# A change to a kernel

A Trainium2 kernel in Tile for eight cores. Each change is traced through the code before it is run; then its result is given, and at the end why.

## The inputs

From the reference program:

~~~python
D_MODEL = 1024
BATCH = 1
SEQ = 256
DEPTH = 1
CHUNK = 64
CONV_DIM = D_MODEL // 2
CONV_WIDTH = 3
ATTN_HEADS = 8
HEAD_DIM = 64
ATTN_DIM = ATTN_HEADS * HEAD_DIM
Q_BLOCK = 128
IN_SPLITS = (CONV_DIM, CONV_DIM, CONV_DIM, ATTN_DIM, ATTN_DIM, ATTN_DIM, ATTN_HEADS, D_MODEL, D_MODEL)
IN_COLS = sum(IN_SPLITS)
N_EXPERTS = 32
TOP_K = 4
D_FF = D_MODEL
SWIGLU_ALPHA = 1.702
SWIGLU_LIMIT = 7.0
ROUTE_BLOCK = 256
RMS_EPS = 1e-5
kernel_name = "hybrid_gated_conv_fox_moe_block"
_drawn_inputs = setup_float32
def setup_float32(seed: int = 0) -> dict:
    key = jax.random.key(0)
    ks = jax.random.split(key, 16)
    f32 = jnp.float32
    nrm = lambda k, shp, s: jax.random.normal(k, shp, f32) * s
    return {
        "x": nrm(ks[0], (BATCH, SEQ, D_MODEL), 1.0),
        "g_mix": 1.0 + nrm(ks[1], (D_MODEL,), 0.02),
        "w_in": nrm(ks[2], (D_MODEL, IN_COLS), D_MODEL ** -0.5),
        "conv_w": nrm(ks[3], (CONV_WIDTH, CONV_DIM), CONV_WIDTH ** -0.5),
        "b_f": 3.0 + nrm(ks[4], (ATTN_HEADS,), 0.5),
        "w_conv_o": nrm(ks[5], (CONV_DIM, D_MODEL), CONV_DIM ** -0.5),
        "w_attn_o": nrm(ks[6], (ATTN_DIM, D_MODEL), ATTN_DIM ** -0.5),
        "w_out": nrm(ks[7], (D_MODEL, D_MODEL), D_MODEL ** -0.5),
        "g_ffn": 1.0 + nrm(ks[8], (D_MODEL,), 0.02),
        "w_router": nrm(ks[9], (D_MODEL, N_EXPERTS), D_MODEL ** -0.5),
        "b_router": nrm(ks[10], (N_EXPERTS,), 0.01),
        "w_gate_up": nrm(ks[11], (N_EXPERTS, D_MODEL, 2 * D_FF), D_MODEL ** -0.5),
        "b_gate_up": nrm(ks[12], (N_EXPERTS, 2 * D_FF), 0.01),
        "w_down": nrm(ks[13], (N_EXPERTS, D_FF, D_MODEL), D_FF ** -0.5),
        "b_down": nrm(ks[14], (N_EXPERTS, D_MODEL), 0.01),
        "g_final": 1.0 + nrm(ks[15], (D_MODEL,), 0.02),
    }
def setup_float32(seed=0):
    import zlib
    import numpy as np
    out = dict(_drawn_inputs(seed))
    spreads = {}
    factors = {'b_gate_up': 8.0, 'b_down': 8.0, 'g_final': 2.861}
    for name, (base, spread) in spreads.items():
        noise = np.random.default_rng([zlib.crc32(name.encode()), seed]).standard_normal(out[name].shape)
        drawn = base * np.exp(spread * noise) if base else spread * noise
        out[name] = __import__('jax').numpy.asarray(drawn.astype(out[name].dtype))
    for name, factor in factors.items():
        out[name] = (out[name] * factor).astype(out[name].dtype)
    return out
def setup_inputs():
    return {k: jnp.asarray(v).astype(jnp.bfloat16) for k, v in setup_float32(0).items()}
~~~

## The kernel

This version passes the check below.

~~~python
import numpy as np
import ml_dtypes
import concourse.bass as bass
import concourse.tile as tile
from concourse import mybir
ALL = ("core_a", "core_b", "hbm")
F32 = mybir.dt.float32
BF = mybir.dt.bfloat16
U32 = mybir.dt.uint32
ALU = mybir.AluOpType
AF = mybir.ActivationFunctionType
AX = mybir.AxisListType
GROUPS = [list(range(8))]
D = 1024
S = 256
NE = 4
CAP = 64
def input_shard_spec():
    return {
        "conv_w": (None, ALL),
        "b_f": (ALL,),
        "w_conv_o": (None, ALL),
        "w_attn_o": (None, ALL),
        "w_out": (None, ALL),
        "w_router": (ALL, None),
        "w_gate_up": (ALL, None, None),
        "b_gate_up": (ALL, None),
        "w_down": (ALL, None, None),
        "b_down": (ALL, None),
    }
def _constants():
    p = np.arange(128)
    ident = np.eye(128, dtype=np.float32)
    mask = np.where(p[None, :] <= p[:, None], 0.0, -1e30)
    k = np.arange(256)
    nu = np.where(p[:, None] <= k[None, :], -1.0, 0.0)
    strict = np.where(p[:, None] < p[None, :], 1.0, 0.0)
    perm = np.zeros((128, 256), np.float32)
    for pp in range(16):
        for t in range(2):
            for q in range(3):
                perm[pp * 6 + t * 3 + q, pp * 8 + t * 4 + q] = 1.0
            perm[pp * 2 + t, 128 + pp * 8 + t * 4 + 3] = 1.0
    iota = np.broadcast_to(np.arange(1.0, CAP + 1), (128, CAP))
    cbf = np.concatenate([ident, mask, nu, strict, perm, iota], axis=1).astype(ml_dtypes.bfloat16)
    blk = np.where(p[:, None] // 4 == p[None, :] // 4, 1.0 / D, 0.0)
    tab = np.zeros((8, 128, 140), np.float32)
    for r in range(8):
        tab[r, :, 0:128] = blk
        tab[r, :, 128:132] = 4 * r + np.arange(4)
        oh = ident[:, 16 * r : 16 * r + 16].astype(ml_dtypes.bfloat16)
        tab[r, :, 132:140] = np.ascontiguousarray(oh).view(np.float32)
    return cbf, tab
def kernel(tc, ins, outs):
    nc = tc.nc
    out = outs[0][:, :, :]
    ins = {k: a[tuple(slice(None) for _ in a.shape)] for k, a in ins.items()}
    v, s, g, pe, sy = nc.vector, nc.scalar, nc.gpsimd, nc.tensor, nc.sync
    cbf_np, tab_np = _constants()
    cbf_d = nc.inline_tensor(cbf_np, name="cbf")
    tab_d = nc.inline_tensor(tab_np, name="tab")
    x = ins["x"][0]
    w_in = ins["w_in"]
    SP = mybir.EngineType.SP
    with (
        tc.sbuf_pool(name="c", bufs=1) as c,
        tc.sbuf_pool(name="w", bufs=27) as wp,
        tc.sbuf_pool(name="t", bufs=2) as tp,
        tc.psum_pool(name="ps", bufs=4) as ps,
    ):
        pid = sy.partition_id()
        pid_g = g.partition_id()
        def t1(shape, dt, name):
            return c.tile(shape, dt, name=name)
        x_sb = t1([128, 2, D], BF, "x_sb")
        cbf = t1([128, 960], BF, "cbf_sb")
        bf_sb = t1([128, 1], BF, "bf_sb")
        vecs = t1([24, 128], BF, "vecs")
        wm = t1([128, 8, 648], BF, "wm")
        woc = t1([128, 8, 128], BF, "woc")
        wo = t1([128, 8, 128], BF, "wo")
        xs = t1([128, 2, 128], BF, "xs")
        wr = t1([128, 32], BF, "wr")
        br = t1([128, 32], BF, "br")
        tab = t1([128, 140], F32, "tab")
        bgu = t1([64, 128], BF, "bgu")
        bd = t1([NE, D], BF, "bd")
        gfin = t1([128, 256], BF, "gfin")
        ones = t1([128, 128], BF, "ones")
        nh = t1([128, 2], F32, "nh")
        up = t1([128, 258], F32, "up")
        sel = t1([128, 1032], BF, "sel")
        v.memset(vecs[:], 0.0)
        s.dma_start(out=vecs[0:8, :], in_=ins["g_mix"].rearrange("(k p) -> k p", p=128))
        s.dma_start(out=vecs[8:16, :], in_=ins["g_ffn"].rearrange("(k p) -> k p", p=128))
        g.dma_start(out=vecs[18:21, 64:128], in_=ins["conv_w"])
        g.dma_start(out=bf_sb[:], in_=ins["b_f"].partition_broadcast(128))
        g.dma_start(out=vecs[16:17, :], in_=ins["g_ffn"].rearrange("(k p) -> k p", p=128)[bass.ds(pid_g, 1), :])
        v.memset(ones[:], 1.0)
        v.memset(nh[:], -0.5)
        v.memset(up[64:128, 0:2], 0.0)
        v.memset(sel[:], 0.0)
        w3 = w_in.rearrange("(k p) n -> p k n", p=128)
        def win(dst, n, src, mult):
            sy.dma_start(out=wm[:, :, dst : dst + n], in_=w3[:, :, bass.ds(pid * mult + src, n)])
        with tc.manual_schedule(engines={SP}):
            sy.dma_start(out=x_sb[:], in_=x.rearrange("(p t) d -> p t d", t=2))
            sy.dma_start(out=cbf[:], in_=cbf_d[:, :])
            win(640, 1, 3072, 1)
            win(576, 64, 2560, 64)
            win(0, 64, 1536, 64)
            win(64, 64, 512, 64)
            win(128, 64, 2048, 64)
            win(192, 64, 1024, 64)
            win(256, 64, 0, 64)
            win(320, 128, 3080, 128)
            win(448, 128, 4104, 128)
            sy.dma_start(out=woc[0:64], in_=ins["w_attn_o"].rearrange("(r p) n -> p r n", p=64))
            sy.dma_start(out=woc[64:128], in_=ins["w_conv_o"].rearrange("(r p) n -> p r n", p=64))
            sy.dma_start(out=wo[:], in_=ins["w_out"].rearrange("(k p) n -> p k n", p=128))
            sy.dma_start(out=wr[:], in_=ins["w_router"])
            hist = []
            def stream(shape, src):
                wt = wp.tile([128, 2048], BF, name="wt")
                n = shape[0] * shape[1]
                dst = wt[:, 0:n].rearrange("p (k n) -> p k n", k=shape[0])
                src = src.rearrange("(k p) n -> p k n", p=128)
                cut = 2 if len(hist) < 36 else 1
                back = 4 if cut == 2 else 3
                w = shape[1] // cut
                for j in range(cut):
                    i = sy.dma_start(out=dst[:, :, j * w : j * w + w], in_=src[:, :, j * w : j * w + w])
                    if len(hist) >= back:
                        tc.add_manual_dep(
                            i.ins,
                            hist[-back].ins.name,
                            mybir.DependencyInfo(mybir.DependencyClass.Sync, mybir.DependencyReason.DATA),
                            reason="few in flight",
                        )
                    hist.append(i)
                return dst
            def load_gu(e):
                gu_t[e] = [stream((1, 2048), ins["w_gate_up"][e, k * 128 : (k + 1) * 128, :])[:, 0, :] for k in range(8)]
            def load_dn(e):
                row = {}
                if e < NE - 1:
                    for j in range(4):
                        d = stream((2, 1024), ins["w_down"][e, j * 256 : (j + 1) * 256, :])
                        for i in range(2):
                            row[2 * j + i] = d[:, i, :]
                else:
                    for c0, c1, parts in ((0, 512, (4, 4)), (512, 768, (8,)), (768, 1024, (4, 2, 2))):
                        k0 = 0
                        for n in parts:
                            d = stream((n, c1 - c0), ins["w_down"][e, k0 * 128 : (k0 + n) * 128, c0:c1])
                            for i in range(n):
                                row[k0 + i, c0] = d[:, i, :]
                            k0 += n
                dn_t[e] = row
            gu_t, dn_t = {}, {}
            load_gu(0)
            for e in range(NE):
                if e + 1 < NE:
                    load_gu(e + 1)
                load_dn(e)
        ident = cbf[:, 0:128]
        mask = cbf[:, 128:256]
        nu = cbf[:, 256:512]
        strict = cbf[:, 512:640]
        perm = cbf[:, 640:896]
        iota = cbf[:, 896:960]
        blk = tab[:, 0:128]
        ids = tab[:, 128:132]
        oh16 = tab[:, 132:140].bitcast(BF)
        def psa(shape, dt=F32):
            return ps.tile(shape, dt, tag="a", name="psa")
        def psb(shape, dt=F32):
            return ps.tile(shape, dt, tag="b", name="psb")
        junk = t1([128, D], BF, "junk")
        junk2 = t1([128, D], BF, "junk2")
        ssq = t1([128, 2], F32, "ssq")
        s.activation(ssq[:], nh[:], AF.Exp)
        s.activation(junk[:], x_sb[:, 0, :], AF.Square, accum_out=ssq[:, 0:1])
        v.tensor_tensor_reduce(junk2[:], x_sb[:, 1, :], x_sb[:, 1, :], 1.0, 0.0, ALU.mult, ALU.add, ssq[:, 1:2])
        rs1 = t1([128, 2], F32, "rs1")
        v.tensor_scalar(rs1[:], ssq[:], 1.0 / D, 1e-5, ALU.mult, ALU.add)
        g.tensor_tensor(rs1[:], rs1[:], nh[:, 0:rs1.shape[1]], ALU.pow)
        g.tensor_copy(xs[:], x_sb[:, :, bass.ds(pid_g * 128, 128)])
        g.dma_start(out=br[:], in_=ins["b_router"].partition_broadcast(128))
        g.dma_start(out=tab[:], in_=tab_d[:, :, :].rearrange("r p e -> p r e")[:, bass.ds(pid_g, 1), :].rearrange("p r e -> p (r e)"))
        g.dma_start(out=bgu[:], in_=ins["b_gate_up"].rearrange("e (m p) -> (e m) p", p=128))
        g.dma_start(out=bd[:], in_=ins["b_down"])
        g.dma_start(
            out=gfin[:],
            in_=ins["g_final"].rearrange("(q c) -> q c", q=4).unsqueeze(0).to_broadcast([32, 4, 256]),
        )
        xn = t1([128, 2, D], BF, "xn")
        for t in range(2):
            v.tensor_scalar(xn[:, t, :], x_sb[:, t, :], rs1[:, t : t + 1], None, ALU.mult)
        vtp = psa([128, 24], BF)
        pe.transpose(vtp[:], vecs[:], ident[0:24, 0:24])
        vT = t1([128, 24], F32, "vT")
        v.tensor_copy(vT[:], vtp[:])
        gmf = vT[:, 0:8]
        gff = vT[:, 8:16]
        gfsf = vT[:, 16:17]
        bff = t1([128, 1], F32, "bff")[:]
        v.tensor_copy(bff, bf_sb[:])
        cwf = vT[:, 18:21]
        hT = t1([128, 8, 256], BF, "hT")
        for k2 in range(2):
            tr = psb([128, 4, 256], BF)
            for kk in range(4):
                for t in range(2):
                    k = k2 * 4 + kk
                    pe.transpose(tr[:, kk, t * 128 : (t + 1) * 128], xn[:, t, k * 128 : (k + 1) * 128], ident)
            for kk in range(4):
                k = k2 * 4 + kk
                ho = hT[:, k, :].rearrange("q (p t) -> q t p", t=2)
                hi = tr[:, kk, :].rearrange("q (t p) -> q t p", t=2)
                if kk % 2 == 0:
                    v.tensor_scalar(ho, hi, gmf[:, k : k + 1], None, ALU.mult)
                else:
                    s.activation(ho, hi, AF.Copy, scale=gmf[:, k : k + 1])
        vf = psb([128, 2, 65])
        for t in range(2):
            for k in range(8):
                pe.matmul(vf[:, t, :], hT[:, k, t * 128 : (t + 1) * 128], wm[:, k, 576:641], start=(k == 0), stop=(k == 7))
        def proj(c0):
            o = psa([128, 256])
            for k in range(8):
                pe.matmul(o[:], wm[:, k, c0 : c0 + 128], hT[:, k, :], start=(k == 0), stop=(k == 7))
            return o
        z = t1([128, 2], F32, "z")
        v.tensor_scalar(z[:], vf[:, :, 64], bff, None, ALU.add)
        az = t1([128, 2], F32, "az")
        v.scalar_tensor_tensor(az[:], z[:], -1.0, z[:], ALU.mult, ALU.max)
        ez = t1([128, 2], F32, "ez")
        s.activation(ez[:], az[:], AF.Exp, scale=-1.0)
        lz = t1([128, 2], F32, "lz")
        s.activation(lz[:], ez[:], AF.Ln, bias=1.0)
        lf = t1([128, 2], F32, "lf")
        v.scalar_tensor_tensor(lf[:], z[:], 0.0, lz[:], ALU.min, ALU.subtract)
        lf4 = t1([128, 4], BF, "lf4")
        v.tensor_copy(lf4[:, 0:2], lf[:])
        v.tensor_tensor(lf4[:, 2:4], lf[:], lf4[:, 0:2], ALU.subtract)
        lfb = t1([128, 4, 128], BF, "lfb")
        v.tensor_copy(lfb[:], lf4[:].unsqueeze(2).to_broadcast([128, 4, 128]))
        vsb = t1([128, 2, 64], BF, "vsb")
        v.tensor_copy(vsb[:], vf[:, :, 0:64])
        qcc = proj(0)
        kcx = proj(128)
        xcb = proj(192)
        qT = t1([64, 256], BF, "qT")
        kT = t1([64, 256], BF, "kT")
        s.activation(qT[:], qcc[0:64, :], AF.Copy, scale=0.125)
        s.activation(kT[:], kcx[0:64, :], AF.Copy)
        ccs = t1([128, 256], F32, "ccs")
        s.activation(ccs[64:128, :], qcc[64:128, :], AF.Copy)
        v.tensor_tensor(up[64:128, 2:258], ccs[64:128, :], kcx[64:128, :], ALU.mult)
        a0 = t1([128, 256], F32, "a0")
        a1 = t1([128, 256], F32, "a1")
        snd1 = t1([128, 256], BF, "snd1")
        v.tensor_scalar(a0[64:128, :], up[64:128, 0:256], cwf[64:128, 0:1], None, ALU.mult)
        v.scalar_tensor_tensor(a1[64:128, :], up[64:128, 1:257], cwf[64:128, 1:2], a0[64:128, :], ALU.mult, ALU.add)
        v.scalar_tensor_tensor(a0[64:128, :], up[64:128, 2:258], cwf[64:128, 2:3], a1[64:128, :], ALU.mult, ALU.add)
        v.tensor_tensor(snd1[64:128, :], a0[64:128, :], xcb[64:128, :], ALU.mult)
        pT0 = psb([128, 2, 128], BF)
        pT1 = psb([128, 128], BF)
        pn = []
        for qt in range(2):
            nk = 128 * (qt + 1)
            sc = psb([128, nk])
            pe.matmul(sc[:], qT[:, qt * 128 : qt * 128 + 128], kT[:, 0:nk], start=True, stop=False)
            for hl in range(2):
                pe.matmul(sc[:], lfb[:, 2 * hl, :], nu[:, 0:nk], start=False, stop=False)
                if qt == 1:
                    pe.matmul(sc[:, 128:256], lfb[:, 2 * hl + 1, :], nu[:, 0:128], start=False, stop=False)
            pe.matmul(sc[:, nk - 128 : nk], ident, mask, start=False, stop=True)
            nm = t1([128, 1], F32, f"nm{qt}")
            v.reduce_max(nm[:], sc[:], axis=AX.X, negate=True)
            pr = t1([128, nk], BF, f"pr{qt}")
            sm = t1([128, 1], F32, f"sm{qt}")
            s.activation(pr[:], sc[:], AF.Exp, bias=nm[:], accum_out=sm[:])
            v.reciprocal(sm[:], sm[:])
            pnq = t1([128, nk], BF, f"pn{qt}")
            v.tensor_scalar(pnq[:], pr[:], sm[:], None, ALU.mult)
            pn.append(pnq)
            pe.transpose(pT0[:, qt, :], pnq[:, 0:128], ident)
            if qt == 1:
                pe.transpose(pT1[:], pnq[:, 128:256], ident)
        pt0 = t1([128, 256], BF, "pt0")
        pt1 = t1([128, 128], BF, "pt1")
        v.tensor_copy(pt0[:], pT0[:].rearrange("p a b -> p (a b)"))
        s.activation(pt1[:], pT1[:], AF.Copy)
        oT = psb([64, 256])
        pe.matmul(oT[:], vsb[:, 0, :], pt0[:], start=True, stop=False)
        pe.matmul(oT[:, 128:256], vsb[:, 1, :], pt1[:], start=False, stop=True)
        v.tensor_copy(snd1[0:64, :], oT[:])
        def gather8(send, recv, pat, mode):
            with tc.collective(replica_groups=GROUPS, shared_outs=[recv], sems=1) as cc:
                (sem,) = cc.sems
                inc = cc.remote_dma_broadcast_einops(recv, send, remote_sem=sem, **{mode: pat})
                cc.wait_inc(sem, inc, acquire=[recv])
        rc1 = t1([128, 8, 256], BF, "rc1")
        gather8(snd1[:], rc1[:], "R p f -> S p R f", "repeat")
        gcp = proj(320)
        gap = proj(448)
        tg = t1([128, 2, 256], F32, "tg")
        s.activation(tg[:, 0, :], gcp[:], AF.Tanh, scale=0.5)
        s.activation(tg[:, 1, :], gap[:], AF.Tanh, scale=0.5)
        v.tensor_scalar(tg[:], tg[:], 0.5, 0.5, ALU.mult, ALU.add)
        yc = psa([128, 256])
        ya = psa([128, 256])
        for r in range(8):
            pe.matmul(ya[:], woc[0:64, r, :], rc1[0:64, r, :], start=(r == 0), stop=(r == 7))
        for r in range(8):
            pe.matmul(yc[:], woc[64:128, r, :], rc1[64:128, r, :], start=(r == 0), stop=(r == 7))
        m0 = t1([128, 256], F32, "m0")
        m1 = t1([128, 256], F32, "m1")
        snd2 = t1([128, 256], BF, "snd2")
        v.tensor_tensor(m1[:], tg[:, 1, :], ya[:], ALU.mult)
        v.tensor_tensor(m0[:], tg[:, 0, :], yc[:], ALU.mult)
        v.tensor_tensor(
            snd2[:].rearrange("q (t p) -> q p t", t=2),
            m0[:].rearrange("q (p t) -> q p t", t=2),
            m1[:].rearrange("q (p t) -> q p t", t=2),
            ALU.add,
        )
        rc2 = t1([128, 8, 256], BF, "rc2")
        gather8(snd2[:], rc2[:], "R p f -> S p R f", "repeat")
        x2T = psa([128, 256])
        for t in range(2):
            pe.matmul(x2T[:, t * 128 : t * 128 + 128], xs[:, t, :], ident, start=(t == 0), stop=False)
        for r in range(8):
            pe.matmul(x2T[:], wo[:, r, :], rc2[:, r, :], start=False, stop=(r == 7))
        x2 = psa([128, 2, 128])
        pe.matmul(x2[:], ident, xs[:], start=True, stop=False)
        for r in range(8):
            for t in range(2):
                pe.matmul(x2[:, t, :], rc2[:, r, t * 128 : t * 128 + 128], wo[:, r, :], start=False, stop=(r == 7 and t == 1))
        xf = t1([128, 256], F32, "xf")
        v.tensor_scalar(xf[:], x2T[:], gfsf, None, ALU.mult)
        xhi = t1([128, 256], BF, "xhi")
        v.tensor_copy(xhi[:], xf[:])
        xlo = t1([128, 256], BF, "xlo")
        v.tensor_tensor(xlo[:], xf[:], xhi[:], ALU.subtract)
        snd3 = t1([128, 194], F32, "snd3")
        snd3b = snd3[:].bitcast(BF)
        lgp = psb([128, 2, 32])
        for t in range(2):
            pe.matmul(lgp[:, t, :], xhi[:, t * 128 : t * 128 + 128], wr[:], start=True, stop=False)
            pe.matmul(lgp[:, t, :], xlo[:, t * 128 : t * 128 + 128], wr[:], start=False, stop=True)
        for t in range(2):
            s.activation(junk[:, 0:128], x2[:, t, :], AF.Square, accum_out=snd3[:, 192 + t : 193 + t])
        s.activation(snd3b[:, 0:256], x2[:].rearrange("p a b -> p (a b)"), AF.Copy)
        v.tensor_copy(snd3[:, 128:192], lgp[:].rearrange("p a b -> p (a b)"))
        rc3 = t1([128, 8, 194], F32, "rc3")
        gather8(snd3[:], rc3[:], "R p f -> S p R f", "repeat")
        xg = rc3[:].rearrange("p r f -> p (r f)").bitcast(BF).rearrange("p (r f) -> p r f", r=8)
        rc2w = rc2[:].rearrange("p r f -> p (r f)")
        warm = psb([128, 512])
        for i in range(18):
            pe.matmul(warm[:] if i < 6 else warm[:].rearrange("p (a b) -> p a b", a=2), ident, rc2w[:, 0:512] if i < 6 else xg[:, 0:2, 0:256], start=True, stop=True)
        lg = t1([128, 66], F32, "lg")
        v.tensor_reduce(lg[:], rc3[:, :, 128:194].rearrange("p r f -> p f r"), AX.X, ALU.add)
        rst = t1([128, 2], F32, "rst")
        v.tensor_scalar(rst[:], lg[:, 64:66], 1.0 / D, 1e-5, ALU.mult, ALU.add)
        g.tensor_tensor(rst[:], rst[:], nh[:, 0:rst.shape[1]], ALU.pow)
        brf = t1([128, 32], F32, "brf")
        v.tensor_copy(brf[:], br[:])
        logit = t1([128, 2, 32], F32, "logit")
        v8 = t1([128, 2, 8], F32, "v8")
        i8 = t1([128, 2, 8], U32, "i8")
        for t in range(2):
            v.scalar_tensor_tensor(logit[:, t, :], lg[:, t * 32 : t * 32 + 32], rst[:, t : t + 1], brf[:], ALU.mult, ALU.add)
            v.max(v8[:, t, :], logit[:, t, :])
            v.max_index(i8[:, t, :], v8[:, t, :], logit[:, t, :])
        i4 = t1([128, 2, 4], F32, "i4")
        v.tensor_copy(i4[:], i8[:, :, 0:4])
        eq = t1([128, 2, NE, 4], F32, "eq")
        for t in range(2):
            v.tensor_tensor(
                eq[:, t],
                i4[:, t, :].unsqueeze(1).to_broadcast([128, NE, 4]),
                ids.unsqueeze(2).to_broadcast([128, NE, 4]),
                ALU.is_equal,
            )
        mk = t1([128, 2, NE], F32, "mk")
        v.tensor_reduce(mk[:], eq[:], AX.X, ALU.add)
        mkb = t1([128, 2, NE], BF, "mkb")
        v.tensor_copy(mkb[:], mk[:])
        pos = psb([128, 2, NE])
        pe.matmul(pos[:, 0, :], strict, mkb[:, 0, :], start=True, stop=True)
        pe.matmul(pos[:, 1, :], ones[:], mkb[:, 0, :], start=True, stop=False)
        pe.matmul(pos[:, 1, :], strict, mkb[:, 1, :], start=False, stop=True)
        posm = t1([128, 2, NE], BF, "posm")
        v.scalar_tensor_tensor(posm[:], pos[:], 1.0, mk[:], ALU.add, ALU.mult)
        hit = t1([128, 2, NE, CAP], BF, "hit")
        og = t1([128, 2, NE, CAP], BF, "og")
        for t in range(2):
            v.tensor_tensor(
                hit[:, t],
                iota.unsqueeze(1).to_broadcast([128, NE, CAP]),
                posm[:, t, :].unsqueeze(2).to_broadcast([128, NE, CAP]),
                ALU.is_equal,
            )
            v.tensor_scalar(og[:, t], hit[:, t], rst[:, t : t + 1], None, ALU.mult)
        xe = hT
        for k2 in range(4):
            gp = psa([128, 2, NE * CAP])
            for kk in range(2):
                k = 2 * k2 + kk
                for t in range(2):
                    pe.matmul(
                        gp[:, kk, :],
                        xg[:, k, t * 128 : t * 128 + 128],
                        og[:, t].rearrange("p e j -> p (e j)"),
                        start=(t == 0),
                        stop=(t == 1),
                    )
            for kk in range(2):
                k = 2 * k2 + kk
                if kk == 0:
                    v.tensor_scalar(xe[:, k, :], gp[:, kk, :], gff[:, k : k + 1], None, ALU.mult)
                else:
                    s.activation(xe[:, k, :], gp[:, kk, :], AF.Copy, scale=gff[:, k : k + 1])
        def gate_up_mm(e, mid=None):
            pg_ = psa([128, 8, CAP])
            pu_ = psa([128, 8, CAP])
            for h, o in ((0, pg_), (1, pu_)):
                pe.matmul(
                    o[:],
                    bgu[:],
                    ident[0:64, e * 16 + h * 8 : e * 16 + h * 8 + 8].unsqueeze(2).to_broadcast([64, 8, CAP]),
                    start=True,
                    stop=False,
                    skip_group_check=True,
                )
            for k in range(8):
                if k == 3 and mid is not None:
                    mid()
                for h, o in ((0, pg_), (1, pu_)):
                    for m in range(8):
                        pe.matmul(
                            o[:, m, :],
                            gu_t[e][k][:, h * 1024 + m * 128 : h * 1024 + m * 128 + 128],
                            xe[:, k, e * CAP : (e + 1) * CAP],
                            start=False,
                            stop=(k == 7 and m == 7),
                            skip_group_check=True,
                        )
            return pg_, pu_
        def swiglu(pre):
            pg_, pu_ = pre
            gg = tp.tile([128, 8, CAP], F32, name="gg")
            th = tp.tile([128, 8, CAP], F32, name="th")
            uu = tp.tile([128, 8, CAP], F32, name="uu")
            act = tp.tile([128, 8, CAP], BF, name="act")
            v.tensor_scalar(gg[:], pg_[:], 7.0, None, ALU.min)
            s.activation(th[:], gg[:], AF.Tanh, scale=0.851)
            v.tensor_scalar(uu[:], pu_[:], 7.0, -7.0, ALU.min, ALU.max)
            v.scalar_tensor_tensor(uu[:], uu[:], 1.0, gg[:], ALU.add, ALU.mult)
            v.scalar_tensor_tensor(act[:], th[:], 1.0, uu[:], ALU.add, ALU.mult)
            return act
        def gate_up(e, mid=None):
            return swiglu(gate_up_mm(e, mid))
        ys = [t1([128, D], BF, f"ys{e2}") for e2 in range(2)]
        def evac(dst, src, n):
            m = n * 7 // 16
            v.tensor_copy(dst[:, 0:m], src[:, 0:m])
            s.activation(dst[:, m:n], src[:, m:n], AF.Copy)
        def rows_of(e):
            return slice((e % 2) * 64, (e % 2) * 64 + 64)
        def down_t(e, act, c0=0, c1=D, mid=None):
            n = (c1 - c0) // 128
            yt = psa([128, n, CAP])
            for k in range(8):
                if k == 5 and mid is not None:
                    mid()
                wk = dn_t[e][k, c0] if e == NE - 1 else dn_t[e][k]
                for m in range(n):
                    pe.matmul(
                        yt[:, m, :],
                        wk[:, m * 128 : m * 128 + 128],
                        act[:, k, :],
                        start=(k == 0 and m == 0),
                        stop=(k == 7 and m == n - 1),
                        skip_group_check=True,
                    )
            ysb = tp.tile([128, 8, CAP], BF, name="ysb")
            evac(ysb[:, 0:n, :].rearrange("p m j -> p (m j)"), yt[:].rearrange("p m j -> p (m j)"), n * CAP)
            return ysb
        def turn(e, ysb, c0=0, c1=D):
            r = rows_of(e)
            yp = psa([128, c1 - c0], BF)
            for m in range((c1 - c0) // 128):
                pe.transpose(yp[r, m * 128 : m * 128 + 128], ysb[:, m, :], ident)
            evac(ys[e // 2][r, c0:c1], yp[r, :], c1 - c0)
        def down_cols(e, act, c0, c1, mid=None):
            r = rows_of(e)
            yp = psa([128, c1 - c0])
            for k in range(8):
                if k == 5 and mid is not None:
                    mid()
                pe.matmul(yp[r, :], act[:, k, :], dn_t[e][k, c0], start=(k == 0), stop=(k == 7))
            evac(ys[e // 2][r, c0:c1], yp[r, :], c1 - c0)
        def comb_piece(c0):
            if c0 == 0:
                return [(t, combA[t][:]) for t in range(2)], 512
            return [(t, (combC if c0 == 512 else combD)[:, t, :]) for t in range(2)], 256
        def combine(e2, c0):
            lst, n = comb_piece(c0)
            for t, dst in lst:
                pe.matmul(
                    dst, sT[:, e2, t, :], ys[e2][:, c0 : c0 + n], start=False, stop=(e2 == 1 and (c0 == 0 or t == 1)), skip_group_check=True
                )
        snd4 = x_sb[:].rearrange("p h (g c) -> p (h g) c", g=4)
        rc4 = [xn[0:96].rearrange("p t (q c) -> p (t q) c", q=4), rc2[0:32]]
        def exchange(i):
            src = snd4[:, 0:6, :] if i == 0 else snd4[:, 6:8, :]
            gather8(src, rc4[i], "R (S p) g c -> S (p g) R c", "rearrange")
        def fold(i):
            n = 96 if i == 0 else 32
            for r in range(8):
                pe.matmul(
                    red[:], perm[0:n, i * 128 : i * 128 + 128], rc4[i][:, r, :], start=False, stop=(i == 1 and r == 7), skip_group_check=True
                )
        v.tensor_copy(
            sel[:].rearrange("p (g x) -> p g x", x=129)[:, :, 0:128:8], oh16.unsqueeze(1).to_broadcast([128, 8, 16])
        )
        with tc.manual_schedule(engines={mybir.EngineType.PE, mybir.EngineType.DVE}):
            pre = gate_up_mm(0)
            nv = t1([128, 2], F32, "nv")
            v.tensor_scalar(nv[:], v8[:, :, 0], -1.0, None, ALU.mult)
            e4 = t1([128, 2, 4], F32, "e4")
            es = t1([128, 2], F32, "es")
            for t in range(2):
                s.activation(e4[:, t, :], v8[:, t, 0:4], AF.Exp, bias=nv[:, t : t + 1], accum_out=es[:, t : t + 1])
            v.reciprocal(es[:], es[:])
            gt = t1([128, 2, NE], F32, "gt")
            gte = t1([128, 2, NE, 4], F32, "gte")
            for t in range(2):
                v.scalar_tensor_tensor(
                    gte[:, t],
                    eq[:, t],
                    es[:, t : t + 1],
                    e4[:, t, :].unsqueeze(1).to_broadcast([128, NE, 4]),
                    ALU.mult,
                    ALU.mult,
                )
            v.tensor_reduce(gt[:], gte[:], AX.X, ALU.add)
            gtb = t1([128, 2, NE], BF, "gtb")
            v.tensor_copy(gtb[:], gt[:])
            gth = t1([128, 2, NE], F32, "gth")
            v.tensor_scalar(gth[:], gt[:], 0.5, None, ALU.mult)
            pg = t1([128, 2, NE, CAP], BF, "pg")
            for t in range(2):
                v.tensor_tensor(pg[:, t], hit[:, t], gth[:, t, :].unsqueeze(2).to_broadcast([128, NE, CAP]), ALU.mult)
            gTp = psb([NE, 2, 128], BF)
            for t in range(2):
                pe.transpose(gTp[:, t, :], gtb[:, t, :], ident)
            gT = t1([NE, 2, 128], BF, "gT")
            s.activation(gT[:], gTp[:], AF.Copy)
            sT = t1([128, 2, 2, 128], BF, "sT")
            sTp = psb([128, 2, 2, 128], BF)
            for e2 in range(2):
                for t in range(2):
                    pe.transpose(sTp[:, e2, t, :], pg[:, t, 2 * e2 : 2 * e2 + 2, :].rearrange("p e j -> p (e j)"), ident)
            s.activation(sT[:], sTp[:], AF.Copy)
            combA = [psb([128, 512]) for t in range(2)]
            combC = psb([128, 2, 256])
            combD = psb([128, 2, 256])
            for c0 in (0, 512, 768):
                lst, n = comb_piece(c0)
                for t, dst in lst:
                    pe.matmul(dst, gT[:, t, :], bd[:, c0 : c0 + n], start=(c0 == 0 or t == 0), stop=False, skip_group_check=True)
            act = {0: swiglu(pre)}
            act[1] = gate_up(1)
            y0 = down_t(0, act[0])
            act[2] = gate_up(2, lambda: turn(0, y0))
            y1 = down_t(1, act[1])
            act[3] = gate_up(3, lambda: turn(1, y1))
            for c0 in (0, 512, 768):
                combine(0, c0)
            red = psa([128, 256])
            for gi in range(8):
                t, q = gi // 4, gi % 4
                pe.matmul(
                    red[:].rearrange("p (r c) -> p r c", r=2),
                    sel[:, gi * 128 : gi * 128 + 128],
                    xg[:, 2 * q : 2 * q + 2, t * 128 : t * 128 + 128],
                    start=(gi == 0),
                    stop=False,
                    skip_group_check=True,
                )
            y2 = down_t(2, act[2])
            turn(2, y2)
            def col0():
                combine(1, 0)
                for t in range(2):
                    evac(snd4[:, 3 * t : 3 * t + 2, :].rearrange("p a b -> p (a b)"), combA[t][:], 512)
            def col2():
                combine(1, 512)
                v.tensor_copy(snd4[:, 2, :], combC[:, 0, :])
                s.activation(snd4[:, 5, :], combC[:, 1, :], AF.Copy)
                exchange(0)
            y3 = down_t(3, act[3], 0, 512)
            y3b = down_t(3, act[3], 512, 768, lambda: turn(3, y3, 0, 512))
            col0()
            turn(3, y3b, 512, 768)
            down_cols(3, act[3], 768, 1024, col2)
            combine(1, 768)
            v.tensor_copy(snd4[:, 6, :], combD[:, 0, :])
            s.activation(snd4[:, 7, :], combD[:, 1, :], AF.Copy)
            exchange(1)
            fold(0)
            fold(1)
        fs = t1([128, 1], F32, "fs")
        s.activation(junk[:, 0:256], red[:], AF.Square, accum_out=fs[:])
        rp = psa([128, 1])
        pe.matmul(rp[:], blk, fs[:], start=True, stop=True)
        rf = t1([128, 1], F32, "rf")
        v.tensor_scalar(rf[:], rp[:], 1e-5, None, ALU.add)
        g.tensor_tensor(rf[:], rf[:], nh[:, 0:rf.shape[1]], ALU.pow)
        snd5 = t1([128, 256], BF, "snd5")
        v.scalar_tensor_tensor(snd5[:], red[:], rf[:], gfin[:], ALU.mult, ALU.mult)
        rc5 = rc1
        gather8(snd5[:], rc5[:], "R p f -> S p R f", "repeat")
        sy.dma_start(out=out[0].rearrange("(s p t) (q c) -> (p t q) s c", t=2, s=8, q=4), in_=rc5[:])
~~~

## The check

Each version is built for the chip and then run in the instruction-level simulator with its race detector on. The run must end, and the outputs must be finite and agree with the reference within bounds. A version can fail by a data race, a semaphore race, a deadlock, NaN or inf, wrong values, a read of memory that it has not written, or a refusal by the build. The simulator fills memory that was never written with NaN and refuses most reads of bytes that still belong to an earlier tile. Tile gives a tile its slot at its first write; tiles of one tag take their slots in the order in which the code first writes them, while other ready work may be reordered; a deadlock over slots is found when the kernel is built.

## Change 1, to the kernel above

~~~diff
--- before.py
+++ after.py
@@ -1,3 +1,4 @@
+from contextlib import ExitStack
 import numpy as np
 import ml_dtypes
 import concourse.bass as bass
@@ -35,11 +36,11 @@
     k = np.arange(256)
     nu = np.where(p[:, None] <= k[None, :], -1.0, 0.0)
     strict = np.where(p[:, None] < p[None, :], 1.0, 0.0)
-    perm = np.zeros((128, 256), np.float32)
+    perm = np.zeros((128, 260), np.float32)
     for pp in range(16):
         for t in range(2):
-            for q in range(3):
-                perm[pp * 6 + t * 3 + q, pp * 8 + t * 4 + q] = 1.0
+            for q in range(2):
+                perm[pp * 4 + t * 2 + q, pp * 8 + t * 4 + q] = 1.0
             perm[pp * 2 + t, 128 + pp * 8 + t * 4 + 3] = 1.0
     iota = np.broadcast_to(np.arange(1.0, CAP + 1), (128, CAP))
     cbf = np.concatenate([ident, mask, nu, strict, perm, iota], axis=1).astype(ml_dtypes.bfloat16)
@@ -68,12 +69,13 @@
         tc.sbuf_pool(name="t", bufs=2) as tp,
         tc.psum_pool(name="ps", bufs=4) as ps,
     ):
+        est = ExitStack()
         pid = sy.partition_id()
         pid_g = g.partition_id()
         def t1(shape, dt, name):
             return c.tile(shape, dt, name=name)
         x_sb = t1([128, 2, D], BF, "x_sb")
-        cbf = t1([128, 960], BF, "cbf_sb")
+        cbf = t1([128, 964], BF, "cbf_sb")
         bf_sb = t1([128, 1], BF, "bf_sb")
         vecs = t1([24, 128], BF, "vecs")
         wm = t1([128, 8, 648], BF, "wm")
@@ -120,13 +122,13 @@
             sy.dma_start(out=wo[:], in_=ins["w_out"].rearrange("(k p) n -> p k n", p=128))
             sy.dma_start(out=wr[:], in_=ins["w_router"])
             hist = []
-            def stream(shape, src):
+            def stream(shape, src, last=False):
                 wt = wp.tile([128, 2048], BF, name="wt")
                 n = shape[0] * shape[1]
                 dst = wt[:, 0:n].rearrange("p (k n) -> p k n", k=shape[0])
                 src = src.rearrange("(k p) n -> p k n", p=128)
                 cut = 2 if len(hist) < 36 else 1
-                back = 4 if cut == 2 else 3
+                back = 4 if cut == 2 else 6 if last else 3
                 w = shape[1] // cut
                 for j in range(cut):
                     i = sy.dma_start(out=dst[:, :, j * w : j * w + w], in_=src[:, :, j * w : j * w + w])
@@ -152,7 +154,7 @@
                     for c0, c1, parts in ((0, 512, (4, 4)), (512, 768, (8,)), (768, 1024, (4, 2, 2))):
                         k0 = 0
                         for n in parts:
-                            d = stream((n, c1 - c0), ins["w_down"][e, k0 * 128 : (k0 + n) * 128, c0:c1])
+                            d = stream((n, c1 - c0), ins["w_down"][e, k0 * 128 : (k0 + n) * 128, c0:c1], True)
                             for i in range(n):
                                 row[k0 + i, c0] = d[:, i, :]
                             k0 += n
@@ -167,8 +169,8 @@
         mask = cbf[:, 128:256]
         nu = cbf[:, 256:512]
         strict = cbf[:, 512:640]
-        perm = cbf[:, 640:896]
-        iota = cbf[:, 896:960]
+        perm = cbf[:, 640:900]
+        iota = cbf[:, 900:964]
         blk = tab[:, 0:128]
         ids = tab[:, 128:132]
         oh16 = tab[:, 132:140].bitcast(BF)
@@ -297,13 +299,14 @@
         pe.matmul(oT[:], vsb[:, 0, :], pt0[:], start=True, stop=False)
         pe.matmul(oT[:, 128:256], vsb[:, 1, :], pt1[:], start=False, stop=True)
         v.tensor_copy(snd1[0:64, :], oT[:])
-        def gather8(send, recv, pat, mode):
-            with tc.collective(replica_groups=GROUPS, shared_outs=[recv], sems=1) as cc:
-                (sem,) = cc.sems
-                inc = cc.remote_dma_broadcast_einops(recv, send, remote_sem=sem, **{mode: pat})
-                cc.wait_inc(sem, inc, acquire=[recv])
+        def send8(cc, i, send, recv, pat, mode):
+            inc = cc.remote_dma_broadcast_einops(recv, send, remote_sem=cc.sems[i], **{mode: pat})
+            cc.wait_inc(cc.sems[i], inc, acquire=[recv])
         rc1 = t1([128, 8, 256], BF, "rc1")
-        gather8(snd1[:], rc1[:], "R p f -> S p R f", "repeat")
+        rc2 = t1([128, 8, 256], BF, "rc2")
+        rc3 = t1([128, 8, 194], F32, "rc3")
+        cc1 = est.enter_context(tc.collective(replica_groups=GROUPS, shared_outs=[rc1[:], rc2[:], rc3[:]], sems=3))
+        send8(cc1, 0, snd1[:], rc1[:], "R p f -> S p R f", "repeat")
         gcp = proj(320)
         gap = proj(448)
         tg = t1([128, 2, 256], F32, "tg")
@@ -327,8 +330,7 @@
             m1[:].rearrange("q (p t) -> q p t", t=2),
             ALU.add,
         )
-        rc2 = t1([128, 8, 256], BF, "rc2")
-        gather8(snd2[:], rc2[:], "R p f -> S p R f", "repeat")
+        send8(cc1, 1, snd2[:], rc2[:], "R p f -> S p R f", "repeat")
         x2T = psa([128, 256])
         for t in range(2):
             pe.matmul(x2T[:, t * 128 : t * 128 + 128], xs[:, t, :], ident, start=(t == 0), stop=False)
@@ -355,8 +357,8 @@
             s.activation(junk[:, 0:128], x2[:, t, :], AF.Square, accum_out=snd3[:, 192 + t : 193 + t])
         s.activation(snd3b[:, 0:256], x2[:].rearrange("p a b -> p (a b)"), AF.Copy)
         v.tensor_copy(snd3[:, 128:192], lgp[:].rearrange("p a b -> p (a b)"))
-        rc3 = t1([128, 8, 194], F32, "rc3")
-        gather8(snd3[:], rc3[:], "R p f -> S p R f", "repeat")
+        send8(cc1, 2, snd3[:], rc3[:], "R p f -> S p R f", "repeat")
+        est.close()
         xg = rc3[:].rearrange("p r f -> p (r f)").bitcast(BF).rearrange("p (r f) -> p r f", r=8)
         rc2w = rc2[:].rearrange("p r f -> p (r f)")
         warm = psb([128, 512])
@@ -501,7 +503,7 @@
             r = rows_of(e)
             yp = psa([128, c1 - c0])
             for k in range(8):
-                if k == 5 and mid is not None:
+                if k == 4 and mid is not None:
                     mid()
                 pe.matmul(yp[r, :], act[:, k, :], dn_t[e][k, c0], start=(k == 0), stop=(k == 7))
             evac(ys[e // 2][r, c0:c1], yp[r, :], c1 - c0)
@@ -516,15 +518,20 @@
                     dst, sT[:, e2, t, :], ys[e2][:, c0 : c0 + n], start=False, stop=(e2 == 1 and (c0 == 0 or t == 1)), skip_group_check=True
                 )
         snd4 = x_sb[:].rearrange("p h (g c) -> p (h g) c", g=4)
-        rc4 = [xn[0:96].rearrange("p t (q c) -> p (t q) c", q=4), rc2[0:32]]
+        cb4 = rc3[:].rearrange("p r f -> p (r f)").bitcast(BF)[:, 0:2048].rearrange("p (r c) -> p r c", r=8)
+        rc4 = [xn[0:64].rearrange("p t (q c) -> p (t q) c", q=4), rc2[0:32], cb4[0:32]]
+        rc5 = rc1
+        cc2 = est.enter_context(
+            tc.collective(replica_groups=GROUPS, shared_outs=[*rc4, rc5[0:64], rc5[64:128]], sems=5)
+        )
         def exchange(i):
-            src = snd4[:, 0:6, :] if i == 0 else snd4[:, 6:8, :]
-            gather8(src, rc4[i], "R (S p) g c -> S (p g) R c", "rearrange")
+            src = snd4[:, 0:4, :] if i == 0 else snd4[:, 2 * i + 2 : 2 * i + 4, :]
+            send8(cc2, i, src, rc4[i], "R (S p) g c -> S (p g) R c", "rearrange")
         def fold(i):
-            n = 96 if i == 0 else 32
+            r0, n, m0 = ((0, 64, 0), (0, 32, 129), (0, 32, 128))[i]
             for r in range(8):
                 pe.matmul(
-                    red[:], perm[0:n, i * 128 : i * 128 + 128], rc4[i][:, r, :], start=False, stop=(i == 1 and r == 7), skip_group_check=True
+                    red[:], perm[r0 : r0 + n, m0 : m0 + 128], rc4[i][:, r, :], start=False, stop=False, skip_group_check=True
                 )
         v.tensor_copy(
             sel[:].rearrange("p (g x) -> p g x", x=129)[:, :, 0:128:8], oh16.unsqueeze(1).to_broadcast([128, 8, 16])
@@ -595,27 +602,25 @@
                     skip_group_check=True,
                 )
             y2 = down_t(2, act[2])
-            turn(2, y2)
-            def col0():
-                combine(1, 0)
-                for t in range(2):
-                    evac(snd4[:, 3 * t : 3 * t + 2, :].rearrange("p a b -> p (a b)"), combA[t][:], 512)
-            def col2():
-                combine(1, 512)
-                v.tensor_copy(snd4[:, 2, :], combC[:, 0, :])
-                s.activation(snd4[:, 5, :], combC[:, 1, :], AF.Copy)
-                exchange(0)
-            y3 = down_t(3, act[3], 0, 512)
-            y3b = down_t(3, act[3], 512, 768, lambda: turn(3, y3, 0, 512))
-            col0()
-            turn(3, y3b, 512, 768)
-            down_cols(3, act[3], 768, 1024, col2)
+            y3 = down_t(3, act[3], 0, 512, lambda: turn(2, y2))
+            turn(3, y3, 0, 512)
+            y3b = down_t(3, act[3], 512, 768)
+            combine(1, 0)
+            for t in range(2):
+                evac(snd4[:, 2 * t : 2 * t + 2, :].rearrange("p a b -> p (a b)"), combA[t][:], 512)
+            exchange(0)
+            def last_piece(i, bank):
+                v.tensor_copy(snd4[:, 2 * i + 2, :], bank[:, 0, :])
+                s.activation(snd4[:, 2 * i + 3, :], bank[:, 1, :], AF.Copy)
+                exchange(i)
+            down_cols(3, act[3], 768, 1024, lambda: turn(3, y3b, 512, 768))
+            combine(1, 512)
+            last_piece(1, combC)
             combine(1, 768)
-            v.tensor_copy(snd4[:, 6, :], combD[:, 0, :])
-            s.activation(snd4[:, 7, :], combD[:, 1, :], AF.Copy)
-            exchange(1)
+            last_piece(2, combD)
             fold(0)
             fold(1)
+            fold(2)
         fs = t1([128, 1], F32, "fs")
         s.activation(junk[:, 0:256], red[:], AF.Square, accum_out=fs[:])
         rp = psa([128, 1])
@@ -625,6 +630,11 @@
         g.tensor_tensor(rf[:], rf[:], nh[:, 0:rf.shape[1]], ALU.pow)
         snd5 = t1([128, 256], BF, "snd5")
         v.scalar_tensor_tensor(snd5[:], red[:], rf[:], gfin[:], ALU.mult, ALU.mult)
-        rc5 = rc1
-        gather8(snd5[:], rc5[:], "R p f -> S p R f", "repeat")
-        sy.dma_start(out=out[0].rearrange("(s p t) (q c) -> (p t q) s c", t=2, s=8, q=4), in_=rc5[:])
+        ov = out[0].rearrange("(s p t) (q c) -> (p t q) s c", t=2, s=8, q=4)
+        for i, eng in enumerate((sy, s)):
+            half = slice(i * 64, i * 64 + 64)
+            send8(cc2, 3 + i, snd5[half], rc5[half], "R p f -> S p R f", "repeat")
+        est.close()
+        for i, eng in enumerate((sy, s)):
+            half = slice(i * 64, i * 64 + 64)
+            eng.dma_start(out=ov[half], in_=rc5[half])
~~~

### Trace

1. The diff, in order.
- `perm` widens to 260 columns; its first block holds 64 rows (q = 0, 1). `cbf` becomes 964 wide and `iota` moves to 900:964.
- `stream` takes `last`, and `back` becomes 6 for expert 3's down weights.
- `gather8` becomes `send8`. `cc1` covers `rc1`, `rc2`, `rc3` with 3 semaphores.
- `down_cols` calls `mid` at k == 4.
- `cc2` is entered before the expert phase, with `shared_outs=[*rc4, rc5[0:64], rc5[64:128]]` and 5 semaphores. `cb4`, a view of `rc3`, is its third receive area.
- `fold` reads three perm windows and no longer sets `stop`.
- The tail order changes, with three exchanges.
- The last gather and the store are halved, and the second store goes to the Activation queue.

2. Constants: 128+128+256+128+260+64 = 964, which matches `cbf`. First block: pp = 0, t = 1, q = 1 sets row 3, column 5; pp = 15, t = 1, q = 1 sets row 63, column 125. Last block: row pp*2+t, column 128+8pp+4t+3, at most 255. Window 129:257 puts the one at 8pp+4t+2 and window 128:256 at 8pp+4t+3; column 256 is zero. So folds 1 and 2 fill q = 2 and q = 3, and fold 0 fills q = 0, 1. The numbers close.

3. Do the sent groups match? `combA[t]` goes to groups 2t and 2t+1, so `(p g)` gives row 4p+2t+q in 64 rows. `last_piece(1, combC)` writes groups 4, 5; `last_piece(2, combD)` writes 6, 7. Each sends 16*2 = 32 rows. `xn[0:64]` viewed as (t q) c is 8 by 256, and `cb4` takes 2048 of the 3104 bf16 elements per partition. Shapes agree.

4. Is missing `stop` on `red` harmful? The first `sel` matmul has `start=(gi == 0)`, and all later ones accumulate with `skip_group_check=True`. The Trainium skill's PSUM page states that `last_mm` has no observable effect. The sums complete either way.

5. PSUM slots of tag "a" in the new tail, four of them: `red`, yt of expert 2, yt of 3, then yp of `turn(2)` at k == 5. Next, `turn(3, y3, 0, 512)` needs yt of 2, already evacuated before `turn(2)` could transpose. Then y3b's yt takes the slot of `turn(2)`'s yp, evacuated before yt of 3. `down_cols` yp takes the slot of yt of 3, freed by the evacuation that `turn(3)` itself needs, and the y3b turn at k == 4 takes the next. Each freed slot depends on earlier work only. `ysb` has two slots: y3b's waits for `turn(2)`'s transposes, which precede it on PE. No cycle appears. `ys[1]` rows 0:64 are written by `turn(2)` and rows 64:128 by `turn(3)` before `combine(1, 0)`; columns 512:768 come from the turn inside `down_cols`, before `combine(1, 512)`.

6. `stream`: the counts are 16 for expert 0's gate, 32 after expert 1's, 36 after two down streams, then single pieces. `back = 6` always finds an entry and only allows more in flight; slot reuse is a separate dependency on `wt`. This closes.

7. `cc1`: can a peer write `rc2` or `rc3` too early? Both are fresh tiles with no earlier reader, and each is read after its own `wait_inc(..., acquire=[recv])`. The three receives use semaphores 0, 1 and 2 separately, so no wait can be met by another's increment. `est.close()` comes before `cc2` is entered, and the stack is empty again then.

8. `cc2`: which of its receive areas still have readers after it is entered? A peer's remote write needs to know that this core has finished with the bytes; opening the collective with `shared_outs` is the only printed place that tells it so. Each area in turn:
- `xn`: read by the `hT` transposes, long before.
- `rc2`: read by `x2T`, `x2` and the warm matmuls through `rc2w`, all before.
- `rc1`: read by `ya` and `yc`, before.
- `rc3` through `cb4`: read by the `lg` reduction, by the warm matmuls from i = 6 on through `xg` and by the `gp` matmuls, before. But `xg` is also a view of `rc3`, and `red` is built from it after the entry, in the manual block: `xg[:, 2 * q : 2 * q + 2, t * 128 : t * 128 + 128]`, for gi = 0 to 7.

9. Do the bytes overlap? `cb4[0:32]` covers bytes 0 to 4095 on partitions 0 to 31. `xg` has 776 bytes per r. At gi = 0 the matmul reads r = 0 and 1, bytes 0:256 and 776:1032, on all 128 partitions. At gi = 2 it reads r = 4 and 5, the latter from 3880. At gi = 7 it reads r = 6 and 7 from 4912, beyond `cb4`. So q = 0, 1 and 2 overlap for both t.

10. Does another line order a peer's third exchange after those matmuls? The peer's `exchange(2)` waits for its own `combD`, a sum of its own experts. Its earlier `exchange(0)` and `exchange(1)` send its own data, and the inputs to `snd4` come from that core's `act`, `ys` and `gT`. Even if the sender waits at `wait_inc` for `exchange(0)` of all eight cores, is that enough? A receipt of this core's `exchange(0)` would follow its `red` matmuls in PE program order, since `combine(1, 0)` comes after them. That chain needs `exchange(2)`'s send to stand behind the wait of exchange 0 or 1. Its source, however, is `snd4[:, 6:8, :]`, whose data dependencies name only `combD`; which queue carries the wait and the send is not printed.

11. Correcting any comfort from step 10: even if issue order on one queue put that send after `wait_inc`, no data dependency expresses it, and only PE to evacuation to send on the slow core would carry it. Before the change, `gather8` opened a collective per exchange, so an area's release was taken at the exchange. That per-exchange release is now gone. The local `acquire=[recv]` orders only this core's later reads after the arrival; it cannot hold back a peer's write.

12. The output: rows `half` of `rc5` are acquired by semaphores 3 and 4 before their stores; 64 partitions each, contiguous `(p t q)` rows at stride 256. SP and Activation may both issue DMAs. The halves are disjoint.

13. Weighing: arithmetic, slots and semaphores hold. The risk is `cb4`: bytes released to peers when `cc2` opens, while eight later matmuls, six of them overlapping, still read them as `xg`. A leading peer's write is then unordered with those reads, which the race detector would report before any wrong value. The remaining doubt is whether the builder's ordering of waits and sends, or its treatment of the late reads, orders the two. A data race is forecast.

Verdict before the run: it fails with a data race (chance of passing: 30 in 100).

### Result

The version failed with a data race.

~~~text
concourse.bass_interp.WorkerRaceCondition: Worker process crashed during simulation: 1 (exit code 1), 2 (exit code 1), 3 (exit code 1), 4 (exit code 1), 5 (exit code 1), 6 (exit code 1), 7 (exit code 1), 8 (exit code 1)
Worker 1 raised bass_rust.RaceCondition: Multi-core race on rc3_443: prior op issued by core 0, current op issued by core 1 (detected on core 0)
WRITE(rc3_443) without proper synchronization with prior op READ(rc3_443) which is core 0 PE instruction #1710, but this WRITE is only synchronized with core 0 PE instructions through #334.
Prior Instruction I-1405 :  PE Matmult wait:S[DMAHOSTGEN0_88]>=32 out=[dt.float32@psa_1404_set:[[256, 128], [1, 256]]] in=[dt.bfloat16@rc3_443_set:[[3104, 128], [388, 2], [1, 128]], dt.bfloat16@sel_127_set:[[1032, 128], [1, 128]]] start_tensor_calc=True stop_tensor_calc=False tile_size=(128, 128) tile_position=(0, 0) ldweights=False  layer=timed_kernel
Current Instruction I-1589 :  PL RemoteDMABroadcastHostgenTriggerAnt wait:S[Activation_88]>=46 out=[dt.bfloat16@rc3_443_set:[[3104, 32], [1, 2048]]] in=[dt.bfloat16@x_sb_110_set+1536:[[2048, 128], [1, 512]]] contiguous_bytes=512 remote_sem=106 remote_sem_name=collective_5_88 local_sem_update=SyncUpdate(sync_type='semaphore', id=132, ant_name='DMAHOSTGEN3_88', update_mode='sem-add-imm', update_value=16, update_reg=None) src_stride_d=4194304 src_stride_i=262144 src_stride_j=512 dst_stride_s=512 dst_stride_i=524288 dst_stride_j=262144 dim_i=16 dim_j=2 dst_shared=False cce=0 cce_dtype=0 replica_gr [cut]
Prior Instruction Traceback:
File "kernel.py", line 596, in kernel
pe.matmul(
Current Instruction Traceback:
File "kernel.py", line 620, in kernel
last_piece(2, combD)
File "kernel.py", line 615, in
~~~

## Trying a fix

Step 8 found it. `rc3_443` is the tile under `cb4` and `xg`. I-1405, core 0's PE #1710, is the gi = 0 `red` matmul; I-1589 is core 1's `exchange(2)`. The release at the `cc2` entry covers only #334. `wm` has no later readers.

~~~diff
--- before.py
+++ after.py
@@ -519,5 +519,5 @@
                 )
         snd4 = x_sb[:].rearrange("p h (g c) -> p (h g) c", g=4)
-        cb4 = rc3[:].rearrange("p r f -> p (r f)").bitcast(BF)[:, 0:2048].rearrange("p (r c) -> p r c", r=8)
+        cb4 = wm[:].rearrange("p k n -> p (k n)")[:, 0:2048].rearrange("p (r c) -> p r c", r=8)
         rc4 = [xn[0:64].rearrange("p t (q c) -> p (t q) c", q=4), rc2[0:32], cb4[0:32]]
         rc5 = rc1
~~~

The last `wm` readers are the `vf` matmuls and the five `proj` calls, all before `cc2` is entered, so its release covers them. `wm` holds 8 * 648 = 5184 bf16 elements per partition and 2048 are taken; no tile is added. The other areas have no late readers. The remaining risk is a fault hidden behind this one, such as the missing `stop` on `red` or the halved final gather; neither looks wrong. Chance of passing: 85 in 100.

The patched version passed the check.

The patched version passes, so no further fault shows in this check, though hunks such as the missing `stop` on `red` are not proven one by one; it was not run on a chip. The release reaches the PE instructions up to #334, not #334 alone. The patch cures the fault: peers' third sends now land in bytes whose readers all precede the release. It adds no wait after the entry and gives up no part of the change; only the third area's place differs.

## Why change 1 failed

The release at a collective's entry covers only accesses traced before it. By default `wait_inc` executes nothing, so the third send stands behind no receipt of exchange 0 or 1, and `acquire=` guards only this core's own accesses. Before the change no exchange of the expert phase wrote into `rc3`: its areas were `xn[0:96]` and `rc2[0:32]`, so `xg` could be read late without any release.

On a chip only the checker objects, as far as the printed lines show: the send needs `combD`, made after all of expert 3's matmuls on the sender, and no run shows a peer lagging enough. The order was nonetheless missing, so this is likelihood from timing, not a guarantee.

The trace in hindsight. The forecast of a data race was right, and steps 8 and 9 decided it.

Step 11 names only later reads for `acquire=`, while this core's later writes of the buffer wait as well; that changes nothing here.

Step 10 left the queue open as not printed. It makes no difference which queue it is: `wait_inc` holds no engine by default, and the message shows the send on the Pool queue waiting for an Activation count. The patched version passed, and no second fault showed.

To carry over. When a collective is opened, look for every read or write of each `shared_outs` area, under any view name, that is traced after the opening and does not wait for the receipt. Such an access is safe only if some other chain puts each peer's write after it; a later `wait_inc` with `acquire=` does not protect it from peers.
